# A change to a kernel

A Trainium2 kernel in Tile for eight cores. Each change is traced through the code before it is run; then its result is given, and at the end why.

## The inputs

From the reference program:

~~~python
D_MODEL = 1024
BATCH = 1
SEQ = 256
DEPTH = 2
GRID_W = 64
CTX_LEN = 256
D_CONV = D_MODEL // 4
CONV_K = 3
D_GMLP = D_MODEL // 4
GMLP_GROUPS = 4
GMLP_CHUNK = 128
HEAD_DIM = 64
N_HEADS = D_MODEL // 128
N_KV_HEADS = N_HEADS // 4
Q_PER_KV = N_HEADS // N_KV_HEADS
WINDOW = 128
ATT_BLOCK = 128
ROPE_BASE = 10000.0
N_BRANCH = 3
D_FF_DENSE = ((8 * D_MODEL // 3) + 255) // 256 * 256
N_EXPERTS = 8
TOP_K = 2
D_FF_EXPERT = 7 * D_MODEL // 2
N_DENSE = (DEPTH + 1) // 2
N_MOE = DEPTH // 2
EPS = 1e-6
NEG_INF = -1e30
OFF_CONV = 0
OFF_GMLP = OFF_CONV + 3 * D_CONV
OFF_Q = OFF_GMLP + 2 * D_GMLP
OFF_K = OFF_Q + N_HEADS * HEAD_DIM
OFF_V = OFF_K + N_KV_HEADS * HEAD_DIM
OFF_GATE = OFF_V + N_KV_HEADS * HEAD_DIM
D_IN = OFF_GATE + N_BRANCH * D_MODEL
KV_W = N_KV_HEADS * HEAD_DIM
kernel_name = "hybrid_parallel_conv_gmlp_swa_moe_dit"
_drawn_inputs = setup_float32
def setup_float32(seed: int = 0) -> dict:
    key = jax.random.key(0)
    ks = jax.random.split(key, 24)
    f32 = jnp.float32
    def nrm(k, shape, scale):
        return jax.random.normal(k, shape, f32) * scale
    D = D_MODEL
    return {
        "x": nrm(ks[0], (BATCH, SEQ, D), 1.0),
        "c": nrm(ks[1], (BATCH, D), 1.0),
        "ctx": nrm(ks[2], (BATCH, CTX_LEN, D), 1.0),
        "c_ctx": nrm(ks[3], (D,), 1.0),
        "w_mod": nrm(ks[4], (DEPTH, D, 6 * D), 0.5 * D ** -0.5),
        "b_mod": nrm(ks[5], (DEPTH, 6 * D), 0.01),
        "norm1_g": 1.0 + nrm(ks[6], (DEPTH, D), 0.05),
        "norm2_g": 1.0 + nrm(ks[7], (DEPTH, D), 0.05),
        "w_in": nrm(ks[8], (DEPTH, D, D_IN), D ** -0.5),
        "conv_w": nrm(ks[9], (DEPTH, CONV_K, D_CONV), CONV_K ** -0.5),
        "gmlp_ws": nrm(ks[10], (DEPTH, GMLP_GROUPS, GMLP_CHUNK, GMLP_CHUNK), GMLP_CHUNK ** -0.5),
        "gmlp_b": 1.0 + nrm(ks[11], (DEPTH, GMLP_GROUPS, GMLP_CHUNK), 0.05),
        "attn_sink": nrm(ks[12], (DEPTH, N_HEADS), 0.5),
        "w_br_conv": nrm(ks[13], (DEPTH, D_CONV, D), D_CONV ** -0.5),
        "w_br_gmlp": nrm(ks[14], (DEPTH, D_GMLP, D), D_GMLP ** -0.5),
        "w_br_attn": nrm(ks[15], (DEPTH, N_HEADS * HEAD_DIM, D), (N_HEADS * HEAD_DIM) ** -0.5),
        "w_out": nrm(ks[16], (DEPTH, D, D), D ** -0.5),
        "ffn_w_gu": nrm(ks[17], (N_DENSE, D, 2 * D_FF_DENSE), D ** -0.5),
        "ffn_w_d": nrm(ks[18], (N_DENSE, D_FF_DENSE, D), D_FF_DENSE ** -0.5),
        "moe_router": nrm(ks[19], (N_MOE, D, N_EXPERTS), D ** -0.5),
        "moe_w_gu": nrm(ks[20], (N_MOE, N_EXPERTS, D, 2 * D_FF_EXPERT), D ** -0.5),
        "moe_w_d": nrm(ks[21], (N_MOE, N_EXPERTS, D_FF_EXPERT, D), D_FF_EXPERT ** -0.5),
        "final_norm_g": 1.0 + nrm(ks[22], (D,), 0.05),
    }
def setup_float32(seed=0):
    import zlib
    import numpy as np
    out = dict(_drawn_inputs(seed))
    spreads = {}
    factors = {'ctx': 11.53, 'gmlp_b': 4.459, 'attn_sink': 50.546}
    for name, (base, spread) in spreads.items():
        noise = np.random.default_rng([zlib.crc32(name.encode()), seed]).standard_normal(out[name].shape)
        drawn = base * np.exp(spread * noise) if base else spread * noise
        out[name] = __import__('jax').numpy.asarray(drawn.astype(out[name].dtype))
    for name, factor in factors.items():
        out[name] = (out[name] * factor).astype(out[name].dtype)
    return out
def setup_inputs():
    return {k: jnp.asarray(v).astype(jnp.bfloat16) for k, v in setup_float32(0).items()}
~~~

## The kernel

This version passes the check below. Parts that the changes do not touch are left out, as marked.

~~~python
from contextlib import ExitStack
import numpy as np
from concourse import mybir
import concourse.bass as bass
from concourse.masks import make_identity
ALL = ("core_a", "core_b", "hbm")
BF = mybir.dt.bfloat16
F32 = mybir.dt.float32
U32 = mybir.dt.uint32
I32 = mybir.dt.int32
ALU = mybir.AluOpType
ACT = mybir.ActivationFunctionType
AX = mybir.AxisListType
G = [list(range(8))]
EPS = 1e-6
NSLOT = 14
NEG = -1e30
def input_shard_spec():
    return {
        "w_mod": (None, None, ALL),
        "b_mod": (None, ALL),
        "norm2_g": (None, ALL),
# ... lines 23 to 33 left out
def _tables():
# ... lines 35 to 46 left out
    return np.ascontiguousarray(tab.astype(np.float32))
def kernel(tc, ins, outs):
    nc = tc.nc
    with ExitStack() as es:
        _body(nc, tc, ins, outs, es)
def _body(nc, tc, ins, outs, es):
    P = es.enter_context(tc.tile_pool(name="const", bufs=1))
    PS = es.enter_context(tc.psum_pool(name="ps", bufs=1))
    def ptile(shape, dt, name):
        return P.tile(shape, dt, name=name)
    ex = ExitStack()
    E_ = ex.enter_context(tc.tile_pool(name="early", bufs=1))
    W = ex.enter_context(tc.tile_pool(name="work", bufs=2))
    def etile(shape, dt, name):
        return E_.tile(shape, dt, name=name)
    def mm():
        return PS.tile([128, 512], F32, name="mm", tag="mm", bufs=5)
    def tp():
        return PS.tile([128, 1024], BF, name="tp", tag="tp", bufs=2)
    def sm():
        return PS.tile([128, 512], F32, name="sm", tag="sm", bufs=1)
    V, S, T = nc.vector, nc.scalar, nc.tensor
# ... lines 69 to 75 left out
    wmod = [E_.tile([128, 8, 768], BF, name="wmod0", tag="big", bufs=2), None]
# ... lines 77 to 80 left out
    nc.scalar.dma_start(out=rows[28:36, :], in_=R8(ins["norm1_g"][0, :]))
    nc.sync.dma_start(out=xin[0][:], in_=xsrc[0].rearrange("(t p) d -> p t d", p=128))
    nc.sync.dma_start(out=wmod[0][:], in_=ins["w_mod"][0].rearrange("(k p) c -> p k c", p=128))
    pid = nc.sync.partition_id()
    pida = nc.scalar.partition_id()
    nc.scalar.dma_start(out=rows2[0:1, :], in_=ins["norm1_g"][1:2, bass.ds(pida * 128, 128)])
    nc.scalar.dma_start(out=rows2[1:3, :], in_=ins["norm2_g"][:, :])
    nc.scalar.dma_start(out=rows2[3:4, :], in_=ins["final_norm_g"].rearrange("(o p) -> o p", o=1))
    ident = ptile([128, 128], BF, "ident")
    make_identity(nc, ident[:])
# ... lines 91 to 101 left out
    tab = ptile([128, 2, 256], F32, "tab")
    win = ins["w_in"]
    kvh = pid // 4
    def kc(l, off, w):
        return win[l, :, bass.ds(off, w)].rearrange("(k p) c -> p k c", p=128)
    LW = [{}, {}]
    def pieces(out, l, off, w, step):
        for k in range(0, 8, step):
            nc.sync.dma_start(out=out[:, k:k + step], in_=win[l, k * 128:(k + step) * 128, bass.ds(off, w)].rearrange("(k p) c -> p k c", p=128))
    def load_first(l, step):
        d = LW[l]
        if l == 0:
            qk, rt, cu = [etile([128, 8, 128], BF, n)[:] for n in ("wqk0", "wrot0", "wcu0")]
        else:
            lb = P.tile([128, 3, 8, 128], BF, name="lb", tag="acts1")
            qk, rt, cu = lb[:, 0], lb[:, 1], lb[:, 2]
        vv = (etile if l == 0 else ptile)([128, 8, 96], BF, f"wvv{l}")
        pieces(qk[:, :, 0:64], l, pid * 64 + 1280, 64, step)
        pieces(qk[:, :, 64:128], l, kvh * 64 + 1792, 64, step)
        pieces(vv[:, :, 0:64], l, kvh * 64 + 1920, 64, step)
        pieces(vv[:, :, 64:96], l, pid * 32 + 1024, 32, step)
        if l == 0:
            nc.sync.dma_start(out=tab[:], in_=tabd[:])
        for j in range(4):
            pieces(cu[:, :, j * 32:j * 32 + 32], l, pid * 32 + 256 * j, 32, step)
        gw = ptile([128, 128], BF, f"gw{l}")
        nc.sync.dma_start(out=gw[:], in_=ins["gmlp_ws"][l, bass.ds(pid // 2, 1)].rearrange("o p q -> p (o q)"))
        gb = ptile([64, 128], BF, f"gb{l}")
        nc.sync.dma_start(out=gb[32:64, :], in_=ins["gmlp_b"][l, bass.ds(pid // 2, 1), :].to_broadcast([32, 128]))
        sk = ptile([128, 1], BF, f"sk{l}")
        nc.sync.dma_start(out=sk[:], in_=ins["attn_sink"][l:l + 1, 0:1].to_broadcast([128, 1]))
        cw = ptile([32, 3], BF, f"cw{l}")
        nc.sync.dma_start(out=cw[:], in_=ins["conv_w"][l].rearrange("k c -> c k"))
        d.update(qk=qk, rt=rt, cu=cu, vv=vv, gw=gw, gb=gb, sk=sk, cw=cw)
    def load_second(l):
        d = LW[l]
        ga = (etile([128, 8, 384], BF, f"wga{l}") if l == 0 else P.tile([128, 8, 384], BF, name="wga1", tag="acts0"))[:]
        for j in range(3):
            pieces(ga[:, :, j * 128:j * 128 + 128], l, pid * 128 + (2048 + 1024 * j), 128, 2)
        br = etile([128, 8, 128], BF, f"wbrn{l}")
        nc.sync.dma_start(out=br[:, 0:2, :], in_=ins["w_br_conv"][l].rearrange("(k p) c -> p k c", p=128))
        nc.sync.dma_start(out=br[:, 2:4, :], in_=ins["w_br_gmlp"][l].rearrange("(k p) c -> p k c", p=128))
        for k in range(0, 4, 2):
            nc.sync.dma_start(out=br[:, 4 + k:6 + k, :], in_=ins["w_br_attn"][l, k * 128:(k + 2) * 128].rearrange("(k p) c -> p k c", p=128))
        wo = (etile if l == 0 else ptile)([128, 8, 128], BF, f"wo{l}")
        for k in range(0, 8, 2):
            nc.sync.dma_start(out=wo[:, k:k + 2, :], in_=ins["w_out"][l, k * 128:(k + 2) * 128].rearrange("(k p) c -> p k c", p=128))
        d.update(ga=ga, br=br, wo=wo)
    def prep_first(l):
        d = LW[l]
        sv = d["qk"].rearrange("p k (b two i) -> p (k b) two i", two=2, i=16)
        dv = d["rt"].rearrange("p k (b two i) -> p (k b) two i", two=2, i=16)
        V.tensor_copy(dv[:, :, 0, :], sv[:, :, 1, :])
        V.tensor_copy(dv[:, :, 1, :], sv[:, :, 0, :])
        skn = ptile([128, 1], F32, f"skn{l}")
        V.tensor_scalar_mul(skn[:], d["sk"][:], -1.0)
        skp = ptile([128, 1], F32, f"skp{l}")
        V.tensor_copy(skp[:], d["sk"][:])
        cwf = ptile([32, 3], F32, f"cwf{l}")
        V.tensor_copy(cwf[:], d["cw"][:])
        pt = tp()
        T.transpose(pt[:, 0:128], d["gw"][:], ident[:])
        gwt = ptile([128, 128], BF, f"gwt{l}")
        V.tensor_copy(gwt[:], pt[:, 0:128])
        cwd = ptile([32, 3, 32], BF, f"cwd{l}")
        for j in range(3):
            V.tensor_scalar_mul(cwd[:, j, :], ident[0:32, 0:32], cwf[:, j:j + 1])
        d.update(skn=skn, skp=skp, cwd=cwd, gwt=gwt)
    def prep_second(l):
        br = LW[l]["br"]
        wb = (etile if l == 0 else ptile)([128, 8, 128], BF, f"wbr{l}")
        for half in range(2):
            pm = mm()
            for j in range(4):
                a = half * 4 + j
                o = pm[:, j * 128:(j + 1) * 128]
                if a < 4:
                    for c2 in range(2):
                        T.matmul(o[64 * c2:64 * c2 + 64, :], lhsT=i32[:, a % 2, :], rhs=br[:, (a // 2) * 2 + c2, :], start=True, stop=True)
                else:
                    for c4 in range(4):
                        T.matmul(o[32 * c4:32 * c4 + 32, :], lhsT=i64[:, a - 4, :], rhs=br[:, 4 + c4, :], start=True, stop=True, skip_group_check=True)
            S.copy(wb[:, half * 4:half * 4 + 4, :], pm[:].rearrange("p (a c) -> p a c", a=4))
        LW[l]["wb"] = wb
    load_first(0, 8)
    xo = []
    for s in range(2):
        t = etile([128, 2, 128], BF, f"xo{s}")
        nc.sync.dma_start(out=t[:], in_=xsrc[s][:, bass.ds(pid * 128, 128)].rearrange("(t p) d -> p t d", p=128))
        xo.append(t)
    load_second(0)
    bufs = {}
    phys = {n: ptile([128, 8, 256], BF, n) for n in ("bxA", "bxB", "bcA", "bcB")}
    for n, b in (("y00", "bxA"), ("mix00", "bxB"), ("xt10", "bxA"), ("red0", "bxB"), ("xt20", "bxA"), ("y10", "bxB"),
                 ("mix10", "bxA"), ("xt3", "bxB"), ("red3", "bxA"), ("xt4", "bxB"),
                 ("y01", "bcA"), ("mix01", "bcB"), ("xt11", "bcA"), ("red1", "bcB"), ("xt21", "bcA")):
        bufs[n] = phys[b]
    for n in ("m0", "m1", "gst0", "gst1"):
        bufs[n] = phys[n] = ptile([128, 8, 24 if n == "gst0" else 12], F32, n)
    for n in ("st10", "st11", "st20", "st21", "st3", "st4"):
        bufs[n] = phys[n] = ptile([128, 8, 2], F32, n)
    cc = es.enter_context(tc.collective(replica_groups=G, shared_outs=[b[:] for b in phys.values()], sems=len(bufs)))
    sems = dict(zip(bufs, cc.sems))
    def xch(name, src, **kw):
        inc = cc.remote_dma_broadcast_einops(bufs[name][:], src, remote_sem=sems[name], **kw)
        cc.wait_inc(sems[name], inc, acquire=[bufs[name][:]])
        return bufs[name]
    AG = dict(repeat="R p f -> S p R f")
    A2A = dict(rearrange="R p S f -> S p R f")
    def rsqrt(v, n, name, mid=()):
        mid = list(mid)
        hv = W.tile([128, n], F32, name=f"hv{name}", tag=f"rs_hv{n}")
        V.tensor_scalar_mul(hv[:], v, -0.5)
        t = W.tile([128, n], F32, name=f"rt{name}", tag=f"rs_t{n}")
# ... lines 216 to 218 left out
        def other():
            if mid:
                mid.pop(0)()
        for _ in range(2):
# ... lines 223 to 232 left out
    me = ptile([128, 2], F32, "me")
    nc.sync.dma_start(out=me[:], in_=eid[0:1, bass.ds((pid // 2) * 2, 2)].to_broadcast([128, 2]))
    iod = nc.inline_tensor(np.tile(np.arange(256, dtype=np.float32), (128, 1)))
    iota = ptile([128, 256], F32, "iota")
    nc.sync.dma_start(out=iota[:], in_=iod[:])
    tri = ptile([128, 128], BF, "tri")
    nc.gpsimd.memset(tri[:], 1.0)
# ... lines 240 to 248 left out
    ET = mybir.EngineType
    order = es.enter_context(ExitStack())
    order.enter_context(tc.manual_schedule(engines={ET.PE, ET.Activation, ET.DVE, ET.Pool}))
    sil = W.tile([16, 128], F32, name="sil")
# ... lines 253 to 261 left out
    M = [None, None]
    own = [None, None]
    SH = [None, None]
    def ada(l):
        pm = sm()
        for j in range(6):
            for k in range(8):
                T.matmul(pm[:, j * 2:j * 2 + 2], lhsT=wmod[l][:, k, j * 128:(j + 1) * 128], rhs=cTv[:, k, :], start=(k == 0), stop=(k == 7))
        mo = ptile([128, 6, 2], F32, f"mown{l}")
        b = cols[:, 16 + 6 * l:22 + 6 * l]
        for w in range(2):
            V.tensor_add(mo[:, :, w], pm[:, 0:12].rearrange("p (j w) -> p j w", w=2)[:, :, w], b)
        buf = xch(f"m{l}", mo[:].rearrange("p j w -> p (j w)"), **AG)
        M[l] = buf[:].rearrange("p r (j w) -> p (r j) w", w=2)
    def ada_tail(l):
        o = ptile([128, 6, 2], F32, f"own{l}")
        src = M[l].rearrange("p (a d) w -> p a d w", d=8)[:, :, bass.ds(pid, 1), :]
        nc.sync.dma_start(out=o[:].rearrange("p a (o w) -> p a o w", o=1), in_=src)
        own[l] = o
        shb = ptile([128, 2, 8, 2], BF, f"shb{l}")
        for i in range(2):
            V.tensor_copy(shb[:, i], M[l][:, i * 24:i * 24 + 8, :])
        SH[l] = shb
# ... lines 285 to 287 left out
    ssq = W.tile([128, 4], F32, name="ssq")
    junk = E_.tile([128, 2, 1024], BF, name="junk")
# ... lines 290 to 292 left out
    vv = W.tile([128, 4], F32, name="vv")
# ... lines 294 to 301 left out
    def turn(s, hk):
        pt = mm()
        ptv = pt[:].bitcast(BF).rearrange("p (k n) -> p k n", k=4)
        for k in range(4):
            for t in range(2):
                kk = hk * 4 + k
                T.transpose(ptv[:, k, t * 128:(t + 1) * 128], xin[s][:, t, kk * 128:(kk + 1) * 128], ident[:])
        return ptv
    def settle(s, hk, ptv):
        for k in range(4):
            kk = hk * 4 + k
            if hk:
                S.activation(h[s][:, kk, :], ptv[:, k, :], ACT.Identity, scale=a1[:, s, kk:kk + 1], bias=M[0][:, kk, s:s + 1])
            else:
                V.tensor_scalar(h[s][:, kk, :], ptv[:, k, :], a1[:, s, kk:kk + 1], M[0][:, kk, s:s + 1], ALU.mult, ALU.add)
# ... lines 317 to 324 left out
    def proj(ps, wt, hh, n=256, c0=0, c1=128, bias=None):
        for k in range(8):
            T.matmul(ps, lhsT=wt[:, k, c0:c1], rhs=hh[:, k, 0:n], start=(k == 0), stop=(k == 7 and bias is None))
        if bias is not None:
            T.matmul(ps, lhsT=bias[0][:, bias[2] + c0:bias[2] + c1], rhs=bias[1][:], start=False, stop=True)
    kT, vS = {}, {}
    gstat = {}
    def first(l, s, hh, full, nrm=None):
        d = LW[l]
        pq, pv = mm(), mm()
        pc = mm() if full else None
        stop = nrm is None
        for j, w in enumerate(("qk", "rt") if s == 0 else ("qk",)):
            for k in range(8):
                T.matmul(pq[:, j * 256:(j + 1) * 256], lhsT=d[w][:, k, :], rhs=hh[:, k, :], start=(k == 0 and (stop or j == 0)), stop=(stop and k == 7), skip_group_check=not stop)
        nv = 96 if full else 64
        for t in range(2):
            for k in range(8):
                T.matmul(pv[:, t * 128:t * 128 + nv], lhsT=hh[:, k, t * 128:(t + 1) * 128], rhs=d["vv"][:, k, 0:nv], start=(k == 0 and (stop or t == 0)), stop=(stop and k == 7), skip_group_check=not stop)
        if full:
            for k in range(8):
                T.matmul(pc[:, 0:256], lhsT=d["cu"][:, k, :], rhs=hh[:, k, :], start=(k == 0), stop=(stop and k == 7), skip_group_check=not stop)
        return pq, pv, pc
    def first_shift(s, ps, full, srow, brow):
        pq, pv, pc = ps
        for j in range(2 if s == 0 else 1):
            T.matmul(pq[:, j * 256:(j + 1) * 256], lhsT=brow[:, j * 128:(j + 1) * 128], rhs=srow[:], start=False, stop=True, skip_group_check=True)
        nv = 96 if full else 64
        for t in range(2):
            T.matmul(pv[:, t * 128:t * 128 + nv], lhsT=srow[:, t * 128:(t + 1) * 128], rhs=brow[:, 256:256 + nv], start=False, stop=True, skip_group_check=True)
        if full:
            T.matmul(pc[:, 0:256], lhsT=brow[:, 352:480], rhs=srow[:], start=False, stop=True, skip_group_check=True)
    kT, vS, qT, yS, uS, vgS, gstat, gA = {}, {}, {}, {}, {}, {}, {}, {}
    def take_qk(l, s, pq, rb=None):
        nm = f"{l}{s}"
        q = W.tile([64, 256], BF, name="q", tag="q")
        k_ = ptile([64, 256], BF, f"kT{nm}")
        if s == 0:
            tb = tab
            if rb is not None:
                tb = W.tile([128, 2, 256], F32, name="tabr")
                V.tensor_mul(tb[:], tab[:], rb[:].unsqueeze(1).to_broadcast([128, 2, 256]))
            t1 = W.tile([128, 2, 256], F32, name="t1")
            V.tensor_mul(t1[:], pq[:].rearrange("p (j n) -> p j n", j=2), tb[:])
            V.tensor_add(q[:], t1[0:64, 0, :], t1[0:64, 1, :])
            V.tensor_add(k_[:], t1[64:128, 0, :], t1[64:128, 1, :])
        elif rb is not None:
            V.tensor_mul(k_[:], pq[64:128, 0:256], rb[64:128, :])
        else:
            V.tensor_copy(q[:], pq[0:64, 0:256])
            S.copy(k_[:], pq[64:128, 0:256])
        qT[nm], kT[nm] = q, k_
    def take_v(l, s, pv, full, rs=None):
        nm = f"{l}{s}"
        v = ptile([128, 2, 64], BF, f"v{nm}")
        vg = W.tile([128, 2, 32], F32, name="vg", tag="vg")
        pvv = pv[:].rearrange("p (t c) -> p t c", c=128)
        if rs is None:
            if full:
                S.activation(vg[:], pvv[:, 0:2, 64:96], ACT.Gelu_apprx_tanh)
            V.tensor_copy(v[:], pvv[:, 0:2, 0:64])
        else:
            for t in range(2):
                if full:
                    S.activation(vg[:, t, :], pvv[:, t, 64:96], ACT.Gelu_apprx_tanh, scale=rs[:, t:t + 1])
            for t in range(2):
                V.tensor_scalar_mul(v[:, t, :], pvv[:, t, 0:64], rs[:, t:t + 1])
        vS[nm], vgS[nm] = v, vg
        if full:
            for t in range(2):
                V.bn_stats(gstat[l][:, s * 12 + t * 6:s * 12 + t * 6 + 6], vg[:, t, :])
    CV = {}
    def take_cu(l, s, pc, rb=None):
        nm = f"{l}{s}"
        u = W.tile([64, 256], BF, name="u", tag="u")
        hs = W.tile([32, 256], F32, name="hs")
        bg = W.tile([32, 256], F32, name="bg")
        ch = W.tile([32, 258], BF, name="ch")
        nc.gpsimd.memset(ch[:], 0.0)
        if rb is None:
            S.activation(u[32:64, :], pc[96:128, 0:256], ACT.Gelu_apprx_tanh)
            S.copy(hs[:], pc[64:96, 0:256])
            S.copy(bg[:], pc[0:32, 0:256])
            V.tensor_mul(ch[:, 1:257], pc[32:64, 0:256], hs[:])
        else:
            ut = W.tile([64, 256], F32, name="ut")
            V.tensor_mul(ut[32:64, :], pc[96:128, 0:256], rb[96:128, :])
            S.activation(u[32:64, :], ut[32:64, :], ACT.Gelu_apprx_tanh)
            V.tensor_mul(hs[:], pc[64:96, 0:256], rb[64:96, :])
            V.tensor_mul(hs[:], hs[:], rb[0:32, :])
            V.tensor_mul(ch[:, 1:257], pc[32:64, 0:256], hs[:])
            V.tensor_mul(bg[:], pc[0:32, 0:256], rb[0:32, :])
        uS[nm] = u
        CV[nm] = ch, bg
    def conv(l, s):
        nm = f"{l}{s}"
        ch, bg = CV[nm]
        y = (etile if l == 0 else ptile)([128, 256], BF, f"ys{nm}")
        yS[nm] = y
        pcv = mm()
        for j in range(3):
            T.matmul(pcv[0:32, 0:256], lhsT=LW[l]["cwd"][:, j, :], rhs=ch[:, j:j + 256], start=(j == 0), stop=(j == 2))
        V.tensor_mul(y[0:32, :], bg[:], pcv[0:32, 0:256])
    def gates_mm(l, s, hh, stop=True):
        pgs = []
        for j0, j1 in ((0, 2), (2, 3)):
            pg = mm()
            for j in range(j0, j1):
                for k in range(8):
                    T.matmul(pg[:, (j - j0) * 256:(j - j0 + 1) * 256], lhsT=LW[l]["ga"][:, k, j * 128:(j + 1) * 128], rhs=hh[:, k, :], start=(k == 0 and (stop or j == j0)), stop=(stop and k == 7), skip_group_check=not stop)
            pgs.append(pg)
        return pgs
    def gates_shift(pgs, srow, brow):
        for j in range(3):
            T.matmul(pgs[j // 2][:, (j % 2) * 256:(j % 2 + 1) * 256], lhsT=brow[:, 480 + j * 128:608 + j * 128], rhs=srow[:], start=False, stop=True, skip_group_check=True)
    def gates_act(l, s, pgs, rb=None):
        ga = (etile if l == 0 else ptile)([128, 3, 256], BF, f"ga{l}{s}")
        for (j0, j1), pg in zip(((0, 2), (2, 3)), pgs):
            n = j1 - j0
            src = pg[:, 0:n * 256].rearrange("p (j n) -> p j n", j=n)
            if rb is not None:
                gt = W.tile([128, 2, 256], F32, name="gt")
                V.tensor_mul(gt[:, 0:n, :], src, rb[:].unsqueeze(1).to_broadcast([128, n, 256]))
                src = gt[:, 0:n, :]
            S.activation(ga[:, j0:j1, :], src, ACT.Tanh, scale=0.5)
        gA[f"{l}{s}"] = ga
    GL = {}
    def gmlp_stats(l, n, mid=()):
        stv = bufs[f"gst{l}"][:].rearrange("p r (t c) -> p t r c", c=6)
        mv = W.tile([128, n, 2], F32, name="mv")
        for t in range(n):
            V.bn_aggr(mv[:, t, :], stv[:, t])
        ve = W.tile([128, n], F32, name="ve")
        V.tensor_scalar_add(ve[:], mv[:, :, 1], EPS)
        GL[l] = mv, rsqrt(ve[:], n, f"G{l}", mid)
    def gmlp_vn(l, s):
        mv, rs = GL[l]
        vn = W.tile([128, 2, 32], BF, name="vn")
        for t in range(2):
            c = s * 2 + t
            V.tensor_scalar(vn[:, t, :], vgS[f"{l}{s}"][:, t, :], mv[:, c, 0:1], rs[:, c:c + 1], ALU.subtract, ALU.mult)
        pg = sm()
        for t in range(2):
            T.matmul(pg[32:64, t * 128:(t + 1) * 128], lhsT=vn[:, t, :], rhs=LW[l]["gwt"][:], start=True, stop=True)
        return pg
    def gmlp_out(l, s, pg):
        nm = f"{l}{s}"
        sp = W.tile([64, 256], F32, name="sp")
        V.tensor_add(sp[32:64, :].rearrange("p (t n) -> p t n", t=2), pg[32:64, 0:256].rearrange("p (t n) -> p t n", t=2), LW[l]["gb"][32:64, :].unsqueeze(1).to_broadcast([32, 2, 128]))
        V.tensor_mul(yS[nm][32:64, :], sp[32:64, :], uS[nm][32:64, :])
    def scores(l, s, n):
        ps = mm()
        qs = qT[f"{l}{s}"][:, n * 128:(n + 1) * 128]
        if s == 0:
            mc = 128 if n == 0 else 0
            T.matmul(ps[:, 0:256], lhsT=qs, rhs=kT[f"{l}0"][:], start=True, stop=False, skip_group_check=True)
            T.matmul(ps[:, mc:mc + 128], lhsT=ident[:], rhs=msk[:, n, :], start=False, stop=True, skip_group_check=True)
            T.matmul(ps[:, 256:512], lhsT=qs, rhs=kT[f"{l}1"][:], start=True, stop=True, skip_group_check=True)
        else:
            T.matmul(ps[:, 0:256], lhsT=qs, rhs=kT[f"{l}1"][:], start=True, stop=True)
        return ps
    def smax_m(l, s, ps):
        w = 512 if s == 0 else 256
        mx = W.tile([128, 1], F32, name="mx", bufs=2)
        V.reduce_max(mx[:], ps[:, 0:w], axis=AX.X)
        nm_ = W.tile([128, 1], F32, name="nm", bufs=2)
        V.tensor_scalar(nm_[:], mx[:], -0.125, LW[l]["skn"][:, 0:1], ALU.mult, ALU.min)
        return ps, nm_, w
    def smax_e(l, x):
        ps, nm_, w = x
        p = W.tile([128, 512], BF, name="p", bufs=2)
        sm_ = W.tile([128, 1], F32, name="sme", bufs=2)
        es_ = W.tile([128, 1], F32, name="es", bufs=2)
        S.activation(es_[:], LW[l]["skp"][:], ACT.Exp, bias=nm_[:, 0:1])
        S.activation(p[:, 0:w], ps[:, 0:w], ACT.Exp, scale=0.125, bias=nm_[:, 0:1], accum_out=sm_[:])
        return p, sm_, es_, w
    def smax_a(l, s, ps):
        return smax_e(l, smax_m(l, s, ps))
    def smax_b(x):
        p, sm_, es_, w = x
        V.tensor_add(sm_[:], sm_[:], es_[:])
        iv = W.tile([128, 1], F32, name="iv", bufs=2)
        V.reciprocal(iv[:], sm_[:])
        pb = W.tile([128, 512], BF, name="pb", bufs=2)
        V.tensor_scalar_mul(pb[:, 0:w], p[:, 0:w], iv[:, 0:1])
        pt = tp()
        for j in range(w // 128):
            T.transpose(pt[:, j * 128:(j + 1) * 128], pb[:, j * 128:(j + 1) * 128], ident[:])
        return pt, w
    def av_a(x):
        pt, w = x
        pT = W.tile([128, 512], BF, name="pT", bufs=2)
        V.tensor_copy(pT[:, 0:w], pt[:, 0:w])
        return pT, w
    def av_b(l, s, n, x):
        pT, w = x
        nk = w // 128
        po = mm()
        vs = ([vS[f"{l}0"][:, 0, :], vS[f"{l}0"][:, 1, :]] if s == 0 else []) + [vS[f"{l}1"][:, 0, :], vS[f"{l}1"][:, 1, :]]
        for j in range(nk):
            T.matmul(po[64:128, 0:128], lhsT=vs[j], rhs=pT[:, j * 128:(j + 1) * 128], start=(j == 0), stop=(j == nk - 1))
        S.copy(yS[f"{l}{s}"][64:128, n * 128:(n + 1) * 128], po[64:128, 0:128])
    def send_y(l, s):
        return xch(f"y{l}{s}", yS[f"{l}{s}"][:], repeat="R (a b) f -> S (R b) a f", sizes={"a": 8})
    def mixed(l, s):
        nm = f"{l}{s}"
        ya, ga = bufs["y" + nm], gA[nm]
        mix = P.tile([128, 256], BF, name="mx" + nm, tag=f"mx{s}")
        t = []
        for j, (a0, a1_) in enumerate(((0, 2), (2, 4), (4, 8))):
            pb = mm()
            for a in range(a0, a1_):
                T.matmul(pb[:, 0:256], lhsT=LW[l]["wb"][:, a, :], rhs=ya[:, a, :], start=(a == a0), stop=(a == a1_ - 1))
            m_ = W.tile([128, 256], F32, name=f"mg{j}")
            V.scalar_tensor_tensor(m_[:], ga[:, j, :], 1.0, pb[:, 0:256], ALU.add, ALU.mult)
            t.append(m_)
        V.tensor_add(t[0][:], t[0][:], t[1][:])
        V.tensor_add(mix[:], t[0][:], t[2][:])
        return xch(f"mix{nm}", mix[:], **AG)
    def wout(l, s):
        ma = bufs[f"mix{l}{s}"]
        po = mm()
        for k in range(8):
            T.matmul(po[:, 0:256], lhsT=LW[l]["wo"][:, k, :], rhs=ma[:, k, :], start=(k == 0), stop=(k == 7))
        return po
    def send_norm(x, a, tag, s):
        xt = P.tile([128, 256], BF, name=f"xs{tag}{s}", tag=f"xs{s or 0}", bufs=2)
        V.tensor_scalar_mul(xt[:], x[:], a)
        xch(f"xt{tag}{s}", xt[:], **AG)
        sq = W.tile([128, 256], BF, name="sq")
        S.activation(sq[:], x[:], ACT.Square)
        ps = sm()
        for t in range(2):
            T.matmul(ps[:, t:t + 1], lhsT=sq[:, t * 128:(t + 1) * 128], rhs=ones[:], start=True, stop=True)
        so = ptile([128, 2], F32, f"so{tag}{s}")
        V.tensor_copy(so[:], ps[:, 0:2])
        xch(f"st{tag}{s}", so[:], **AG)
    def recv_rstd(tag, s, mid=()):
        st = bufs[f"st{tag}{s}"]
        v = W.tile([128, 2], F32, name="v2")
        V.tensor_reduce(v[:], st[:].rearrange("p r t -> p t r"), axis=AX.X, op=ALU.add)
        V.tensor_scalar(v[:], v[:], 1.0 / 1024, EPS, ALU.mult, ALU.add)
        return rsqrt(v[:], 2, f"N{tag}{s}", mid), v
    def norm_a(tag, s, mid=()):
        rs, v = recv_rstd(tag, s, mid)
        sv = W.tile([128, 2, 2], BF, name="sv")
        V.memset(sv[:], 0.0)
        V.tensor_mul(sv[:, :, s], v[:], rs[:])
        dgs = []
        for t in range(2):
            dg = W.tile([128, 128], F32, name="dg", bufs=2)
            V.tensor_scalar_mul(dg[:], identf[:], rs[:, t:t + 1])
            dgs.append(dg)
        return rs, sv, dgs
    def norm_b(x):
        rs, sv, dgs = x
        pr = tp()
        for t in range(2):
            T.transpose(pr[0:2, t * 128:(t + 1) * 128], sv[:, t, :], ident[:])
        srow = W.tile([2, 256], BF, name="srow", bufs=2)
        S.copy(srow[:], pr[0:2, 0:256])
        pb = sm()
        for t in range(2):
            T.matmul(pb[:, t * 128:(t + 1) * 128], lhsT=onesf[:], rhs=dgs[t][:], start=True, stop=True)
        rb = W.tile([128, 256], F32, name="rb", bufs=2)
        S.copy(rb[:], pb[:, 0:256])
        return rs, rb, srow
    def brows(l, i, parts, name):
        w = sum(c for _, c in parts)
        out = (etile if l == 0 else ptile)([2, w], BF, name)
        o = 0
        for wt, c in parts:
            for c0 in range(0, c, 384):
                n = min(384, c - c0)
                pm = mm()
                for k in range(8):
                    T.matmul(pm[0:2, 0:n], lhsT=SH[l][:, i, k, :], rhs=wt[:, k, c0:c0 + n], start=(k == 0), stop=(k == 7))
                S.copy(out[:, o:o + n], pm[0:2, 0:n])
                o += n
        return out
    def gain(l, par, s, grow, name):
        a = ptile([128, 1], F32, name)
        V.scalar_tensor_tensor(a[:], own[l][:, par, s:s + 1], 1.0, cols[:, grow:grow + 1], ALU.add, ALU.mult)
        return a
    def halfgate(l, par, s, name, f=0.5):
        a = ptile([128, 1], F32, name)
        V.tensor_scalar_mul(a[:], own[l][:, par, s:s + 1], f)
        return a
    wgu = E_.tile([128, 8, 704], BF, name="wgu", tag="big", bufs=2)
    gsrc = ins["ffn_w_gu"][0]
    for j in range(2):
        for k in range(0, 8, 2):
            nc.sync.dma_start(out=wgu[:, k:k + 2, j * 352:(j + 1) * 352], in_=gsrc[k * 128:(k + 2) * 128, bass.ds(pid * 352 + 2816 * j, 352)].rearrange("(k p) c -> p k c", p=128))
    wfd = etile([128, 3, 1024], BF, "wfd")
    dsrc = ins["ffn_w_d"][0]
    for k in range(3):
        n = 128 if k < 2 else 96
        for j in range(2):
            nc.sync.dma_start(out=wfd[0:n, k, j * 512:(j + 1) * 512], in_=dsrc[k * 128:k * 128 + n, j * 512:(j + 1) * 512])
    wmod[1] = E_.tile([128, 8, 768], BF, name="wmod1", tag="big", bufs=2)
    for k in range(8):
        nc.sync.dma_start(out=wmod[1][:, k, :], in_=ins["w_mod"][1, k * 128:(k + 1) * 128, :])
    load_first(1, 8)
    load_second(1)
    rtr = ptile([128, 8, 8], BF, "rtr")
    nc.sync.dma_start(out=rtr[:], in_=ins["moe_router"][0].rearrange("(k p) e -> p k e", p=128))
    x1, x2 = [None, None], [None, None]
    gstat[0] = ptile([128, 24], F32, "gs0")
    f1 = first(0, 1, h[1], True)
    take_qk(0, 1, f1[0])
    take_v(0, 1, f1[1], True)
    f0 = first(0, 0, h[0], True)
    take_v(0, 0, f0[1], True)
    xch("gst0", gstat[0][:], **AG)
    take_cu(0, 1, f1[2])
    take_cu(0, 0, f0[2])
    take_qk(0, 0, f0[0])
    sc = [scores(0, 1, n) for n in range(2)]
    pg1 = gates_mm(0, 1, h[1])
    sa = [smax_a(0, 1, p) for p in sc]
    conv(0, 1)
    conv(0, 0)
    sc0 = [scores(0, 0, n) for n in range(2)]
    sb = [smax_b(x) for x in sa]
    at = [av_a(x) for x in sb]
    gates_act(0, 1, pg1)
    for n in range(2):
        av_b(0, 1, n, at[n])
    pg0 = gates_mm(0, 0, h[0])
    sm0 = []
    gmlp_stats(0, 4, [lambda n=n: sm0.append(smax_m(0, 0, sc0[n])) for n in range(2)])
    sa = [smax_e(0, x) for x in sm0]
    pg = gmlp_vn(0, 1)
    gmlp_out(0, 1, pg)
    send_y(0, 1)
    sb = [smax_b(x) for x in sa]
    pg = gmlp_vn(0, 0)
    at = [av_a(x) for x in sb]
    gates_act(0, 0, pg0)
    for n in range(2):
        av_b(0, 0, n, at[n])
    gmlp_out(0, 0, pg)
    send_y(0, 0)
    prep_second(0)
    bf0 = brows(0, 1, [(wgu[:, :, 0:352], 352), (wgu[:, :, 352:704], 352)], "bf0")
    mixed(0, 1)
    mixed(0, 0)
    pt = tp()
    T.transpose(pt[:, 0:128], rows2[:], ident[:])
    V.tensor_copy(cols[:, 36:40], pt[:, 0:4])
    for s in (1, 0):
        pt = tp()
        for t in range(2):
            T.transpose(pt[:, t * 128:(t + 1) * 128], xo[s][:, t, :], ident[:])
        S.copy(x0T[s][:], pt[:, 0:256])
    FC = ((0, 128), (128, 256), (256, 352))
    def ffn_mm(s, i, stop=False):
        xt = bufs[f"xt1{s}"]
        f0, f1 = FC[i]
        pg = mm()
        for j in range(2):
            for k in range(8):
                T.matmul(pg[0:f1 - f0, j * 256:(j + 1) * 256], lhsT=wgu[:, k, 352 * j + f0:352 * j + f1], rhs=xt[:, k, :], start=(k == 0 and j == 0), stop=False, skip_group_check=True)
        return pg
    def ffn_act(s, i, pg, nrm, act):
        f0, f1 = FC[i]
        n = f1 - f0
        for j in range(2):
            T.matmul(pg[0:n, j * 256:(j + 1) * 256], lhsT=bf0[:, 352 * j + f0:352 * j + f1], rhs=nrm[2][:], start=False, stop=True, skip_group_check=True)
        gu = W.tile([128, 2, 256], F32, name="gu")
        V.tensor_mul(gu[0:n], pg[0:n, :].rearrange("p (j n) -> p j n", j=2), nrm[1][0:n, :].unsqueeze(1).to_broadcast([n, 2, 256]))
        sg = W.tile([128, 256], F32, name="sg")
        S.activation(sg[0:n, :], gu[0:n, 0, :], ACT.Silu)
        V.tensor_mul(act[0:n, i, :], sg[0:n, :], gu[0:n, 1, :])
    def ffn_down(s, act):
        part = E_.tile([128, 8, 256], BF, name="part", bufs=2)
        for dd in range(4):
            pd = mm()
            for j in range(2):
                d = dd * 2 + j
                for i, (f0, f1) in enumerate(FC):
                    n = f1 - f0
                    T.matmul(pd[:, j * 256:(j + 1) * 256], lhsT=wfd[0:n, i, d * 128:(d + 1) * 128], rhs=act[0:n, i, :], start=(i == 0), stop=(i == 2))
            if dd % 2:
                V.tensor_copy(part[:, dd * 2:dd * 2 + 2, :], pd[:].rearrange("p (j n) -> p j n", j=2))
            else:
                S.copy(part[:, dd * 2:dd * 2 + 2, :], pd[:].rearrange("p (j n) -> p j n", j=2))
        xch(f"red{s}", part[:], **A2A)
    def res2(s):
        rd = bufs[f"red{s}"]
        pr = mm()
        for k in range(8):
            T.matmul(pr[:, 0:256], lhsT=ident[:], rhs=rd[:, k, :], start=(k == 0), stop=(k == 7))
        x2[s] = ptile([128, 256], F32, f"x2{s}")
        V.scalar_tensor_tensor(x2[s][:], pr[:, 0:256], own[0][:, 5, s:s + 1], x1[s][:], ALU.mult, ALU.add)
        send_norm(x2[s], g2[s][:, 0:1], 2, s)
    def res1(s):
        po = wout(0, s)
        x1[s] = ptile([128, 256], F32, f"x1{s}")
        V.scalar_tensor_tensor(x1[s][:], po[:, 0:256], hg[s][:, 0:1], x0T[s][:], ALU.mult, ALU.add)
        send_norm(x1[s], g1[s][:, 0:1], 1, s)
# ... lines 726 to 728 left out
    p0 = ffn_mm(1, 0)
    na = norm_a(1, 1)
    p1 = ffn_mm(1, 1)
    n1 = norm_b(na)
    act1, act0 = W.tile([128, 3, 256], BF, name="act"), W.tile([128, 3, 256], BF, name="act")
    ffn_act(1, 0, p0, n1, act1)
    res1(0)
    ffn_act(1, 1, p1, n1, act1)
    p2 = ffn_mm(1, 2)
    ffn_act(1, 2, p2, n1, act1)
    ada(1)
    p0 = ffn_mm(0, 0)
    na = norm_a(1, 0)
    ffn_down(1, act1)
    n0 = norm_b(na)
    ffn_act(0, 0, p0, n0, act0)
    p1 = ffn_mm(0, 1)
    ffn_act(0, 1, p1, n0, act0)
    p2 = ffn_mm(0, 2)
    ffn_act(0, 2, p2, n0, act0)
    ada_tail(1)
    g2 = [gain(1, 1, s, 36, f"ga11{s}") for s in range(2)]
    res2(1)
    ffn_down(0, act0)
    prep_first(1)
    d1 = LW[1]
    b1 = brows(1, 0, [(d1["qk"], 128), (d1["rt"], 128), (d1["vv"][:], 96), (d1["cu"], 128), (d1["ga"], 384)], "b1")
    lgb = ptile([128, 8], F32, "lgb")
    res2(0)
    shx = E_.tile([128, 8, 128], BF, name="shx", bufs=1)
    V.tensor_copy(shx[:], SH[1][:, 1, :, 0:1].to_broadcast([128, 8, 128]))
    prep_second(1)
    plb = sm()
    for k in range(8):
        T.matmul(plb[:, 0:8], lhsT=shx[:, k, :], rhs=rtr[:, k, :], start=(k == 0), stop=(k == 7))
    V.tensor_copy(lgb[:], plb[:, 0:8])
    ex.close()
    WB = es.enter_context(tc.tile_pool(name="wexpB", bufs=1, reuse_waits="tile"))
    wl = ExitStack()
    W = wl.enter_context(tc.tile_pool(name="workL", bufs=1, reuse_waits="tile"))
    half = pid % 2
    def load_gu(i, u, few):
        w_ = WB.tile([128, 8, 2, 256], BF, name="we", tag="we", bufs=NSLOT)
        src = ins["moe_w_gu"][0, i]
        st = 8 if few else 2
        for j in range(2):
            for k in range(0, 8, st):
                nc.sync.dma_start(out=w_[:, k:k + st, j, :], in_=src[k * 128:(k + st) * 128, bass.ds(half * 1792 + (j * 3584 + u * 256), 256)].rearrange("(k p) c -> p k c", p=128))
        return w_
    def load_d(i, u, few):
        w_ = WB.tile([128, 4, 1024], BF, name="we", tag="we", bufs=NSLOT)
        src = ins["moe_w_d"][0, i]
        n = min(4, 14 - u * 4)
        if few:
            nc.sync.dma_start(out=w_[:, 0:n, :], in_=src[u * 512:u * 512 + n * 128, :].rearrange("(k p) c -> p k c", p=128))
        else:
            for k in range(n):
                for j in range(2):
                    nc.sync.dma_start(out=w_[:, k, j * 512:(j + 1) * 512], in_=src[u * 512 + k * 128:u * 512 + (k + 1) * 128, j * 512:(j + 1) * 512])
        return w_
    plan = []
    for i in range(2):
        plan += [(load_gu, i, u) for u in range(7)] + [(load_d, i, u) for u in range(4)]
    wexp = {}
    def load_units(lo, hi, few):
        for f, i, u in plan[lo:hi]:
            wexp[f is load_d, i, u] = f(i, u, few)
    load_units(0, NSLOT, False)
    gstat[1] = ptile([128, 12], F32, "gs1")
    hg1 = halfgate(1, 2, 0, "hg1")
    g3 = gain(1, 4, 0, 38, "ga21")
    na = norm_a(2, 1)
    f1 = first(1, 1, bufs["xt21"], False, True)
    nc1 = norm_b(na)
    first_shift(1, f1, False, nc1[2], b1)
    take_qk(1, 1, f1[0], nc1[1])
    take_v(1, 1, f1[1], False, nc1[0])
    hx = bufs["xt20"]
    na = norm_a(2, 0)
    f0 = first(1, 0, hx, True, True)
    nx1 = norm_b(na)
    first_shift(0, f0, True, nx1[2], b1)
    take_v(1, 0, f0[1], True, nx1[0])
    xch("gst1", gstat[1][:], **AG)
    take_qk(1, 0, f0[0], nx1[1])
    pg0 = gates_mm(1, 0, hx, False)
    sc0 = [scores(1, 0, n) for n in range(2)]
    gates_shift(pg0, nx1[2], b1)
    take_cu(1, 0, f0[2], nx1[1])
    conv(1, 0)
    sa = [smax_a(1, 0, p) for p in sc0]
    gmlp_stats(1, 2)
    sb = [smax_b(x) for x in sa]
    pg = gmlp_vn(1, 0)
    gmlp_out(1, 0, pg)
    at = [av_a(x) for x in sb]
    for n in range(2):
        av_b(1, 0, n, at[n])
    send_y(1, 0)
    gates_act(1, 0, pg0, nx1[1])
    mixed(1, 0)
    po = wout(1, 0)
    x3 = ptile([128, 256], F32, "x3")
    V.scalar_tensor_tensor(x3[:], po[:, 0:256], hg1[:, 0:1], x2[0][:], ALU.mult, ALU.add)
    def send3(x, a, tag):
        send_norm(x, a, tag, "")
    send3(x3, g3[:, 0:1], 3)
    order.close()
    wl.close()
    W = es.enter_context(tc.tile_pool(name="workM", bufs=1, reuse_waits="tile"))
    def ltile(shape, dt, name, tag=None):
        return W.tile(shape, dt, name=name, tag=tag or name)
    xt3 = bufs["xt3"]
    lg = W.tile([128, 2, 8], F32, name="lg")
    pl = sm()
    for t in range(2):
        for k in range(8):
            T.matmul(pl[:, t * 8:(t + 1) * 8], lhsT=xt3[:, k, t * 128:(t + 1) * 128], rhs=rtr[:, k, :], start=(k == 0), stop=(k == 7))
    htok = ltile([128, 2, 1024], BF, "htok", "hB")
    pts = []
    for t in range(2):
        pt = tp()
        for k in range(8):
            T.transpose(pt[:, k * 128:(k + 1) * 128], xt3[:, k, t * 128:(t + 1) * 128], ident[:])
        pts.append(pt)
    rs3 = recv_rstd(3, "")[0]
    for t in range(2):
        V.scalar_tensor_tensor(lg[:, t, :], pl[:, t * 8:(t + 1) * 8], rs3[:, t:t + 1], lgb[:], ALU.mult, ALU.add)
        S.activation(htok[:, t, :], pts[t][:], ACT.Copy, scale=rs3[:, t:t + 1])
    top = W.tile([128, 2, 8], F32, name="top")
    ix = W.tile([128, 2, 8], U32, name="ix")
    for t in range(2):
        V.max(out=top[:, t, :], in_=lg[:, t, :])
        V.max_index(out=ix[:, t, :], in_max=top[:, t, :], in_values=lg[:, t, :])
    eq = W.tile([128, 2, 2, 2], F32, name="eq")
    for i in range(2):
        V.tensor_scalar(eq[:, :, :, i].rearrange("p c t -> p t c"), ix[:, :, 0:2], me[:, i:i + 1], None, ALU.is_equal)
    mask = W.tile([128, 2, 2], F32, name="mask")
    V.tensor_add(mask[:], eq[:, 0], eq[:, 1])
    maskb = W.tile([128, 2, 2], BF, name="maskb")
    V.tensor_copy(maskb[:], mask[:])
    pp = sm()
    T.matmul(pp[:, 0:2], lhsT=tri[:], rhs=maskb[:, 0, :], start=True, stop=True, skip_group_check=True)
    T.matmul(pp[:, 2:4], lhsT=tri[:], rhs=maskb[:, 1, :], start=True, stop=False, skip_group_check=True)
    T.matmul(pp[:, 2:4], lhsT=onesb[:], rhs=maskb[:, 0, :], start=False, stop=True, skip_group_check=True)
    T.matmul(pp[:, 4:6], lhsT=onesb[:], rhs=maskb[:, 0, :], start=True, stop=False, skip_group_check=True)
    T.matmul(pp[:, 4:6], lhsT=onesb[:], rhs=maskb[:, 1, :], start=False, stop=True, skip_group_check=True)
    cnt = W.tile([1, 4], I32, name="cnt")
    V.tensor_scalar_max(cnt[:, 0:2], pp[0:1, 4:6], 1.0)
    c2 = W.tile([1, 2], F32, name="c2")
    V.tensor_scalar(c2[:], pp[0:1, 4:6], 128.5, 255.0, ALU.is_ge, ALU.mult)
    V.tensor_scalar_add(cnt[:, 2:4], c2[:], 1.0)
    pos = W.tile([128, 2, 2], F32, name="pos")
    V.tensor_copy(pos[:], pp[:, 0:4].rearrange("p (t i) -> p t i", t=2))
    _, nv_ = nc.values_load_multi_w_load_instructions(cnt[0:1, :], engines=(mybir.EngineType.PE,), min_val=1, max_val=256)
    sr = [T.shape_register(4 + i) for i in range(4)]
    mv_ins = T.move_shape(sr, [[(1, n)] for n in nv_])
    dep = mybir.DependencyClass.NoSync
    def dmm(out, lhsT, rhs, r, **kw):
        x = T.matmul(out.shape_from_register(sr[r]), lhsT=lhsT, rhs=rhs.shape_from_register(sr[r]), **kw)
        tc.add_manual_dep(x.ins, mv_ins.ins.name, dep, mybir.DependencyReason.DATA) if False else None
        return x
    se = []
    for i in range(2):
        e_ = ltile([128, 2, 256], BF, f"se{i}")
        for t in range(2):
            V.tensor_scalar(e_[:, t, :], iota[:], pos[:, t, i:i + 1], mask[:, t, i:i + 1], ALU.is_equal, ALU.mult)
        se.append(e_)
    df = W.tile([128, 2], F32, name="df")
    V.tensor_sub(df[:], top[:, :, 0], top[:, :, 1])
    th = W.tile([128, 2], F32, name="th")
    S.activation(th[:], df[:], ACT.Tanh, scale=0.5)
    gate = W.tile([128, 2, 2], F32, name="gate")
    V.tensor_sub(gate[:], eq[:, 0], eq[:, 1])
    for t in range(2):
        V.scalar_tensor_tensor(gate[:, t, :], gate[:, t, :], th[:, t:t + 1], mask[:, t, :], ALU.mult, ALU.add)
    V.tensor_scalar_mul(gate[:], gate[:], 0.5)
    banks = [mm() for _ in range(5)]
    for b in banks:
        V.memset(b[:], 0.0)
    nb = [0]
    def bank():
        nb[0] += 1
        return banks[nb[0] % 5]
    def ev(o, i, n):
        if n % 2:
            S.copy(o, i)
        else:
            V.tensor_copy(o, i)
    hg = []
    for i in range(2):
        h_ = ltile([128, 8, 256], BF, f"hg{i}", f"hg{i}")
        for kk in range(4):
            ph = bank()
            for k in range(2):
                for t in range(2):
                    d = (kk * 2 + k) * 128
                    dmm(ph[:, k * 256:(k + 1) * 256], htok[:, t, d:d + 128], se[i][:, t, :], i, start=(t == 0), stop=(t == 1))
            if kk % 2:
                for k in range(2):
                    S.activation(h_[:, kk * 2 + k, :], ph[:, k * 256:(k + 1) * 256], ACT.Identity, bias=M[1][:, 24 + kk * 2 + k, 0:1])
            else:
                V.tensor_add(h_[:, kk * 2:kk * 2 + 2, :], ph[:].rearrange("p (k n) -> p k n", k=2), M[1][:, 24 + kk * 2:26 + kk * 2, 0:1].to_broadcast([128, 2, 256]))
        hg.append(h_)
    gT = []
    for i in range(2):
        g_ = W.tile([128, 2, 256], BF, name="selg")
# ... lines 936 to 942 left out
        V.tensor_copy(x[:], pt[:, 0:512].rearrange("p (s n) -> p s n", s=2))
        gT.append(x)
    load_units(NSLOT, len(plan), True)
    ye = []
    for i in range(2):
        a_ = P.tile([128, 14, 256], BF, name=f"ac{i}", tag=f"acts{i}")
        for f in range(14):
            w_ = wexp[False, i, f // 2]
            pg = bank()
            c = (f % 2) * 128
            for j in range(2):
                for k in range(8):
                    dmm(pg[:, j * 256:(j + 1) * 256], w_[:, k, j, c:c + 128], hg[i][:, k, :], i, start=(k == 0), stop=(k == 7))
            sg = WB.tile([128, 256], F32, name="sgm", bufs=2)
            S.activation(sg[:], pg[:, 0:256], ACT.Silu)
            V.tensor_mul(a_[:, f, :], sg[:], pg[:, 256:512])
        yT = ltile([128, 8, 256], BF, f"yT{i}", ("hA", "hB")[i])
        for dd in range(4):
# ... lines 961 to 967 left out
        for st in range(2):
# ... lines 969 to 971 left out
            ev(y_[:, st, :], pt[:], st)
        ye.append(y_)
    part = ltile([128, 8, 256], BF, "partm")
    for dd in range(4):
        pd = bank()
        for j in range(2):
            d = (dd * 2 + j) * 128
            o_ = pd[:, j * 256:(j + 1) * 256]
            for i in range(2):
                T.matmul(o_, lhsT=ye[i][:, 0, d:d + 128], rhs=gT[i][:, 0, :], start=(i == 0), stop=False, skip_group_check=True)
            for i in range(2):
                dmm(o_, ye[i][:, 1, d:d + 128], gT[i][:, 1, :], 2 + i, start=False, stop=(i == 1), skip_group_check=True)
        ev(part[:, dd * 2:dd * 2 + 2, :], pd[:].rearrange("p (j n) -> p j n", j=2), dd)
    rd = xch("red3", part[:], **A2A)
# ... lines 986 to 993 left out
    for t in range(2):
# ... lines 995 to 997 left out
        V.tensor_scalar_mul(o[:, t, :], pt[:], rs[:, t:t + 1])
        nc.sync.dma_start(out=outs[0][0, t * 128:(t + 1) * 128, :], in_=o[:, t, :])
~~~

## The check

Each version is built for the chip and then run in the instruction-level simulator with its race detector on. The run must end, and the outputs must be finite and agree with the reference within bounds. A version can fail by a data race, a semaphore race, a deadlock, NaN or inf, wrong values, a read of memory that it has not written, or a refusal by the build. The simulator fills memory that was never written with NaN and refuses most reads of bytes that still belong to an earlier tile. Tile gives a tile its slot at its first write; tiles of one tag take their slots in the order in which the code first writes them, while other ready work may be reordered; a deadlock over slots is found when the kernel is built. The race detector takes semaphore waits and drains, with what follows from them, as order. Queue order serves between TensorE's matmuls and transposes, except in the row-tile case below; on another engine it does not order a compute instruction's write after an earlier compute instruction's read, whatever the distance. It also counts as data races, when nothing orders them, two engines on one PSUM bank and 32-partition quadrant, reads included; two matmuls from different row tiles of one tiling mode into one bank and quadrant; and two Pool instructions in which different Q7 cores both read or both write the same 16 partitions, the cores being counted from each operand's start partition. A wait on an engine's compute instruction covers its earlier compute instructions. Most reads of SBUF or PSUM bytes last written under another tensor's name are refused, padding included.

## Change 1, to the kernel above

~~~diff
--- before.py
+++ after.py
@@ -613,8 +613,8 @@
     wgu = E_.tile([128, 8, 704], BF, name="wgu", tag="big", bufs=2)
     gsrc = ins["ffn_w_gu"][0]
     for j in range(2):
-        for k in range(0, 8, 2):
-            nc.sync.dma_start(out=wgu[:, k:k + 2, j * 352:(j + 1) * 352], in_=gsrc[k * 128:(k + 2) * 128, bass.ds(pid * 352 + 2816 * j, 352)].rearrange("(k p) c -> p k c", p=128))
+        for k in range(8):
+            nc.sync.dma_start(out=wgu[:, k, j * 352:(j + 1) * 352], in_=gsrc[k * 128:(k + 1) * 128, bass.ds(pid * 352 + 2816 * j, 352)])
     wfd = etile([128, 3, 1024], BF, "wfd")
     dsrc = ins["ffn_w_d"][0]
     for k in range(3):
@@ -623,8 +623,9 @@
             nc.sync.dma_start(out=wfd[0:n, k, j * 512:(j + 1) * 512], in_=dsrc[k * 128:k * 128 + n, j * 512:(j + 1) * 512])
     wmod[1] = E_.tile([128, 8, 768], BF, name="wmod1", tag="big", bufs=2)
     for k in range(8):
-        nc.sync.dma_start(out=wmod[1][:, k, :], in_=ins["w_mod"][1, k * 128:(k + 1) * 128, :])
-    load_first(1, 8)
+        for j in range(2):
+            nc.sync.dma_start(out=wmod[1][:, k, j * 384:(j + 1) * 384], in_=ins["w_mod"][1, k * 128:(k + 1) * 128, j * 384:(j + 1) * 384])
+    load_first(1, 4)
     load_second(1)
     rtr = ptile([128, 8, 8], BF, "rtr")
     nc.sync.dma_start(out=rtr[:], in_=ins["moe_router"][0].rearrange("(k p) e -> p k e", p=128))
@@ -645,6 +646,7 @@
     conv(0, 1)
     conv(0, 0)
     sc0 = [scores(0, 0, n) for n in range(2)]
+    prep_second(0)
     sb = [smax_b(x) for x in sa]
     at = [av_a(x) for x in sb]
     gates_act(0, 1, pg1)
@@ -665,10 +667,10 @@
         av_b(0, 0, n, at[n])
     gmlp_out(0, 0, pg)
     send_y(0, 0)
-    prep_second(0)
-    bf0 = brows(0, 1, [(wgu[:, :, 0:352], 352), (wgu[:, :, 352:704], 352)], "bf0")
     mixed(0, 1)
+    bf0 = [brows(0, 1, [(wgu[:, :, j * 352:(j + 1) * 352], 352)], f"bf0{j}") for j in range(1)]
     mixed(0, 0)
+    bf0.append(brows(0, 1, [(wgu[:, :, 352:704], 352)], "bf01"))
     pt = tp()
     T.transpose(pt[:, 0:128], rows2[:], ident[:])
     V.tensor_copy(cols[:, 36:40], pt[:, 0:4])
@@ -690,7 +692,7 @@
         f0, f1 = FC[i]
         n = f1 - f0
         for j in range(2):
-            T.matmul(pg[0:n, j * 256:(j + 1) * 256], lhsT=bf0[:, 352 * j + f0:352 * j + f1], rhs=nrm[2][:], start=False, stop=True, skip_group_check=True)
+            T.matmul(pg[0:n, j * 256:(j + 1) * 256], lhsT=bf0[j][:, f0:f1], rhs=nrm[2][:], start=False, stop=True, skip_group_check=True)
         gu = W.tile([128, 2, 256], F32, name="gu")
         V.tensor_mul(gu[0:n], pg[0:n, :].rearrange("p (j n) -> p j n", j=2), nrm[1][0:n, :].unsqueeze(1).to_broadcast([n, 2, 256]))
         sg = W.tile([128, 256], F32, name="sg")
@@ -751,8 +753,14 @@
     res2(1)
     ffn_down(0, act0)
     prep_first(1)
+    na = norm_a(2, 1)
+    f1 = first(1, 1, bufs["xt21"], False, True)
     d1 = LW[1]
     b1 = brows(1, 0, [(d1["qk"], 128), (d1["rt"], 128), (d1["vv"][:], 96), (d1["cu"], 128), (d1["ga"], 384)], "b1")
+    nc1 = norm_b(na)
+    first_shift(1, f1, False, nc1[2], b1)
+    take_qk(1, 1, f1[0], nc1[1])
+    take_v(1, 1, f1[1], False, nc1[0])
     lgb = ptile([128, 8], F32, "lgb")
     res2(0)
     shx = E_.tile([128, 8, 128], BF, name="shx", bufs=1)
@@ -797,12 +805,6 @@
     gstat[1] = ptile([128, 12], F32, "gs1")
     hg1 = halfgate(1, 2, 0, "hg1")
     g3 = gain(1, 4, 0, 38, "ga21")
-    na = norm_a(2, 1)
-    f1 = first(1, 1, bufs["xt21"], False, True)
-    nc1 = norm_b(na)
-    first_shift(1, f1, False, nc1[2], b1)
-    take_qk(1, 1, f1[0], nc1[1])
-    take_v(1, 1, f1[1], False, nc1[0])
     hx = bufs["xt20"]
     na = norm_a(2, 0)
     f0 = first(1, 0, hx, True, True)
@@ -814,12 +816,13 @@
     pg0 = gates_mm(1, 0, hx, False)
     sc0 = [scores(1, 0, n) for n in range(2)]
     gates_shift(pg0, nx1[2], b1)
+    sm0 = []
+    gmlp_stats(1, 2, [lambda n=n: sm0.append(smax_m(1, 0, sc0[n])) for n in range(2)])
+    sa = [smax_e(1, x) for x in sm0]
+    pg = gmlp_vn(1, 0)
     take_cu(1, 0, f0[2], nx1[1])
     conv(1, 0)
-    sa = [smax_a(1, 0, p) for p in sc0]
-    gmlp_stats(1, 2)
     sb = [smax_b(x) for x in sa]
-    pg = gmlp_vn(1, 0)
     gmlp_out(1, 0, pg)
     at = [av_a(x) for x in sb]
     for n in range(2):
@@ -833,6 +836,12 @@
     def send3(x, a, tag):
         send_norm(x, a, tag, "")
     send3(x3, g3[:, 0:1], 3)
+    banks = [mm() for _ in range(5)]
+    for i, b in enumerate(banks):
+        if i % 2:
+            S.mul(b[:].rearrange("p (j n) -> p j n", j=2), iota[:].unsqueeze(1).to_broadcast([128, 2, 256]), 0.0)
+        else:
+            V.memset(b[:], 0.0)
     order.close()
     wl.close()
     W = es.enter_context(tc.tile_pool(name="workM", bufs=1, reuse_waits="tile"))
@@ -903,9 +912,6 @@
     for t in range(2):
         V.scalar_tensor_tensor(gate[:, t, :], gate[:, t, :], th[:, t:t + 1], mask[:, t, :], ALU.mult, ALU.add)
     V.tensor_scalar_mul(gate[:], gate[:], 0.5)
-    banks = [mm() for _ in range(5)]
-    for b in banks:
-        V.memset(b[:], 0.0)
     nb = [0]
     def bank():
         nb[0] += 1
~~~

### Trace

1. Hunks in order.
- `wgu`: one row block per DMA, tag `big`.
- `wmod[1]`: two 384-column DMAs per block; `load_first(1, 4)` halves the pieces.
- `prep_second(0)`: moved between `sc0` and `smax_b`; touches PSUM tag `mm` and writes `wbr0`.
- `bf0`: a list of two [2, 352] tiles, made after each `mixed`; `ffn_act` indexes `bf0[j][:, f0:f1]`.
- The stream 1 block of layer 1 (`norm_a(2, 1)` to `take_v(1, 1, ...)`): moved before `ex.close()`, so its `W` tiles come from `work`, not `workL`.
- Layer 1 `gmlp_stats`, `smax_m`, `smax_e`, `gmlp_vn`: moved ahead of `take_cu` and `conv`.
- `banks`: allocated and zeroed after `send3`, odd ones by `S.mul` on `iota`.

2. Do the DMAs cover the same bytes? For `wgu`, k runs 0..7 and j 0..1. The first trip writes [128, 352] from rows 0:128, a middle one (k=4, j=0) takes rows 512:640, and the last rows 896:1024 into columns 352:704. Source and destination shapes match. For `wmod[1]`, 0:384 and 384:768 cover 768 columns. In `pieces` with step 4, k is 0 and 4. Coverage is complete. `wmod[1]` is still the third `big` tile over two slots, written after `wgu`.

3. Can `prep_second(0)` starve on `mm` (five slots)? `sc` is released by `smax_a`, and the `conv` tiles by `V.tensor_mul(y[0:32, :], ...)`. Still held are `pg1` (2) and `sc0` (2), so one slot remains. Half 0 takes it; `S.copy(wb[:, half * 4:...])` frees it for half 1. That copy stands on ScalarE after `smax_a` and ahead of `gates_act(0, 1, pg1)`, and it needs only its own matmuls. Slots come from a free pool at first write, so one free slot is enough. Its operands `i32`, `i64` and `br` are older: `load_second(0)` issues the `br` DMAs well before.

4. Is `wbr0` ready for `mixed(0, 1)`? `LW[l]["wb"] = wb` runs earlier than before. The shift matmuls keep their flags and output partitions, so their PSUM behaviour does not change.

5. `bf0`: `brows` with one part of 352 runs one chunk, n = 352, o = 0, filling [2, 352]. For j = 0 the columns come from `wgu[:, :, 0:352]`, for j = 1 from `wgu[:, :, 352:704]`. `FC` ends at 352, so the last slice is 256:352, in range. The old slice `352 * j + f0` names the same weight columns. Names `bf00` and `bf01` are distinct, and both exist before the first `ffn_act`.

6. Stream 1, layer 1. Is everything written before the early read? `st21` and `xt21` are sent in `res2(1)`, two calls earlier. `d1["qk"]` and `vv` come from `load_first(1, 4)`; `skn` is not needed here. `b1` is complete before `first_shift`. `take_v` with `full=False` never touches `gstat[1]`, which is created later. `xch("st21", ...)` waits on its own semaphore, and no core's `st21` depends on the moved code, so no cross-core cycle arises.

7. Slots there: `first(1, 1, ...)` holds `pq` and `pv`. `brows` then wants five tiles in turn (128, 128, 96, 128, 384 wide), each released by its `S.copy`. Peak is 2 plus up to 3 in flight, of five. Would strict rotation put the fourth `pm` on `pq`? Allocation is from free slots, so the slot of an earlier `pm` serves. The `sm` tile in `norm_b` is released by `S.copy(rb[:], ...)` before `res2(0)` wants `sm`.

8. Does a `work` tile outlive `ex.close()`? `nc1` (rs, rb, srow) is last read by `take_v(1, 1, ...)`, before the close. `kT11` and `v11` are `ptile`s. `q` and `vg` of "11" live in `work`, but that path writes neither, and layer 1 reads only `qT["10"]` and `vgS["10"]`. Nothing dangles.

9. Remote buffers: `xt21` is in `bcA`, whose list ends with it, and it is now read earlier. `xt20` in `bxA` is read by `first` and `gates_mm`, both on TensorE ahead of `av_b`; `send_y(1, 0)` depends on `av_b`, and a peer's `mix10` needs every core's y10. That chain survives.

10. Layer 1 softmax order. At `scores`, `pc` (1), `pg0` (2) and `sc0` (2) fill all five slots. Now `smax_m` and `smax_e` come first and free `sc0` without needing an `mm` slot; then `take_cu` frees `pc`, and `conv` gets a slot. The body of `rsqrt` is partly left out; layer 0 also passes two `mid` calls, and the visible `mid` mechanism does not use `n`. `workL` has one buffer, but `mx`, `nm`, `p`, `sme` and `es` ask for two. `rs_hv2` and `rs_t2` are shared with `norm_a(2, 0)`, whose `rs` was last read in `take_v(1, 0, ...)`, earlier.

11. `gmlp_vn` holds `sm` across `take_cu`, `conv` and `smax_b`. Those use `mm` and `tp` only, and `gmlp_out` frees it. `gmlp_out` reads `uS["10"]` (`take_cu`) and writes into `yS["10"]` (`conv`), both still above it.

12. `banks`: five tiles need every `mm` slot. `pg0` ends at `gates_act`, the `pb` tiles at `scalar_tensor_tensor`, and `po` at `x3`; all precede. From there to the old place only `sm()` and `tp()` are called, and those lines are printed. Is the odd write legal? The Trainium skill's PSUM page lets ScalarE write PSUM in 4-byte dtypes; this is fp32. Output and input are both [128, 2, 256], and 512 fp32 is one bank.

13. Can the product be NaN? `iota` is 0..255 from `nc.inline_tensor`, loaded by `nc.sync.dma_start(out=iota[:], ...)`; finite times 0.0 is 0. The whole bank is written, so full-width reads after `dmm` meet zeros. `dmm` starts with `start=(t == 0)` or `start=(k == 0)`, so accumulation does not lean on the seed. The bank writers on two engines use different banks, and Tile orders the later matmuls after them.

14. No fault remains on the printed lines. The riskiest new access is the `brows` run while `pq` and `pv` are held; `S.copy(out[:, o:o + n], pm[0:2, 0:n])` closes it by releasing each `pm` at once. The forecast is that the version passes, with slot order in `mm` as the main doubt.

Verdict before the run: it passes the check (chance of passing: 77 in 100).

### Result

The version passed the check.

## Why change 1 passed

A near version read memory that it had not written, or went out of bounds:

~~~text
concourse.bass_interp.WorkerFailure: Worker process crashed during simulation: 1 (exit code 1), 2 (exit code 1), 3 (exit code 1), 4 (exit code 1), 5 (exit code 1), 6 (exit code 1), 7 (exit code 1), 8 (exit code 1)
Worker 1 raised RuntimeError: Attempt to read data for psum tensor mm_2137 (id: 113) accessed memory that's potentially conflicting with
- mm_1948 (line 63, id: 102)
(The other workers' errors are in this exception's `raised`, and on stderr.)
~~~

From that version to this one:

~~~diff
--- before.py
+++ after.py
@@ -837,4 +837,10 @@
         send_norm(x, a, tag, "")
     send3(x3, g3[:, 0:1], 3)
+    banks = [mm() for _ in range(5)]
+    for i, b in enumerate(banks):
+        if i % 2:
+            S.mul(b[:].rearrange("p (j n) -> p j n", j=2), iota[:].unsqueeze(1).to_broadcast([128, 2, 256]), 0.0)
+        else:
+            V.memset(b[:], 0.0)
     order.close()
     wl.close()
@@ -907,5 +913,4 @@
         V.scalar_tensor_tensor(gate[:, t, :], gate[:, t, :], th[:, t:t + 1], mask[:, t, :], ALU.mult, ALU.add)
     V.tensor_scalar_mul(gate[:], gate[:], 0.5)
-    banks = [mm() for _ in range(5)]
     nb = [0]
     def bank():
~~~

The place most easily broken is the seeding of `banks`. The later matmuls go through `shape_from_register(sr[r])`, with a count known only at run time, while the readers take whole banks: `S.activation(sg[:], pg[:, 0:256], ACT.Silu)`, `pg[:, 256:512]`, `ph[:]`. Columns past the count are written by no matmul, so they keep what the bank held before.

The near version has `banks = [mm() for _ in range(5)]` and no fill. Its message says a read of psum tensor `mm_2137` touched memory "potentially conflicting with" `mm_1948`: the bytes still belonged to the earlier tile of that slot. The message does not name the reading instruction; a full-width read of a bank after `dmm` is the likely one.

The rule comes from the check: most reads of bytes that still hold another tile's data are refused. This version writes all 512 fp32 columns of each of the five banks under the new tile's name, `V.memset(b[:], 0.0)` for i = 0, 2, 4 and `S.mul(...)` for i = 1, 3, before any `dmm`. The `S.mul` result is finite because `iota` holds 0 to 255. Its 4-byte ScalarE write to PSUM agrees with the Trainium skill's page on PSUM.

On a chip. No chip run of this version is shown, and a pass in the simulator leaves that open.

The trace in hindsight. Step 13 decided it: "The whole bank is written, so full-width reads after `dmm` meet zeros". It did not spell out that the matmul width is a run-time count. Step 12 says "the `pb` tiles at `scalar_tensor_tensor`"; those of `mixed` are meant, and that holds. Step 7 says "up to 3 in flight, of five", which fits pq and pv plus three. Step 14 ranks `brows` as riskiest; the near version shows the bank fill was the tighter place. Step 10 rests partly on the left-out body of `rsqrt`, and steps 3 and 7 on slot allocation from a free pool. The pass settles the `mm` slot doubt for the build. Three statements are inexact, without harm to the forecast. Step 13's "meet zeros" holds only for a bank's first use: `bank()` hands the five banks out again, so later the columns past a smaller count can hold finite leftovers of an earlier `dmm`, still under the same tile's name. Step 13 also gives every `dmm` group a starting `dmm`, but the `dmm` calls into `o_` have `start=False`; their group is begun by a full-width `T.matmul` with `start=(i == 0)`, so they do not lean on the seed either. Step 6's "two calls earlier" is a miscount: `ffn_down(0, act0)` and `prep_first(1)` stand between `res2(1)` and `norm_a(2, 1)`, so `res2(1)` is the third call before it.

To carry over. When PSUM tiles are written at a run-time width and read at full width, check that every newly allocated bank is filled across its whole read width under its own name before the first read, especially when the allocation and its fill are moved together.
